# A change to a kernel

A Trainium2 kernel in raw Bass. Each change is traced through the code before it is run; then its result is given, and at the end why.

## The inputs

From the reference program:

~~~python
D_MODEL = 1024
BATCH = 1
SEQ = 256
DEPTH = 1
DEC_BATCH = 8
DEC_SEQ = 8
PAST_LEN = 2048
PAGE_SIZE = 128
N_META = 16
HEAD_DIM = 64
A_WIDTH = D_MODEL // 2
A_HEADS = A_WIDTH // HEAD_DIM
B_WIDTH = D_MODEL // 2
B_HEADS = B_WIDTH // HEAD_DIM
W_LORA = 64
A_LORA = 64
G_LORA = 128
A_PROJ = 3 * A_WIDTH + W_LORA + A_LORA + G_LORA
B_PROJ = 3 * B_WIDTH + B_HEADS
P_TOTAL = A_PROJ + B_PROJ + 2 * D_MODEL
N_GROUPS = 4
EXP_PER_GROUP = 8
N_EXPERTS = N_GROUPS * EXP_PER_GROUP
TOP_K_IN_GROUP = 2
EXPERT_FF = D_MODEL // 4
Q_BLOCK = 128
RMS_EPS = 1e-6
GN_EPS = 64e-5
NEG_INF = -1e30
kernel_name = 'rwkv7_fox_gated_hier_moe_step'
~~~

The reference program's inputs, by name, type and shape:

~~~text
x_prompt: float32 [1, 256, 1024]
x_sample: float32 [8, 8, 1024]
cache_k: float32 [1, 160, 128, 8, 64]
cache_v: float32 [1, 160, 128, 8, 64]
cache_logf: float32 [1, 160, 128, 8]
state_rwkv: float32 [1, 8, 8, 64, 64]
state_shift: float32 [1, 8, 1792]
page_table: int32 [8, 16]
meta_tokens: float32 [16, 1024]
ln1_w: float32 [1, 1024]
w_in: float32 [1, 1024, 5384]
rwkv_mu: float32 [1, 1792]
rwkv_w0: float32 [1, 512]
rwkv_w2: float32 [1, 64, 512]
rwkv_a0: float32 [1, 512]
rwkv_a2: float32 [1, 64, 512]
rwkv_g2: float32 [1, 128, 512]
rwkv_k_k: float32 [1, 512]
rwkv_k_a: float32 [1, 512]
rwkv_r_k: float32 [1, 8, 64]
rwkv_lnx_w: float32 [1, 512]
rwkv_lnx_b: float32 [1, 512]
fox_q_norm: float32 [1, 64]
fox_k_norm: float32 [1, 64]
fox_f_bias: float32 [1, 8]
proj_a: float32 [1, 512, 1024]
proj_b: float32 [1, 512, 1024]
w_out: float32 [1, 1024, 1024]
ln2_w: float32 [1, 1024]
router_grp: float32 [1, 1024, 4]
router_exp: float32 [1, 1024, 32]
exp_w1: float32 [1, 32, 1024, 256]
exp_w3: float32 [1, 32, 1024, 256]
exp_w2: float32 [1, 32, 256, 1024]
ln_f: float32 [1024]
~~~

## The kernel

This version passes the check below. Parts that the changes do not touch are left out, as marked.

~~~python
import math
import concourse.bass as bass
from concourse import mybir
from contextlib import ExitStack
DM, SEQ, NMETA, HD = 1024, 256, 16, 64
DB, DS = 8, 8
PAGE, NPAGES = 128, 16
AW = BW = DM // 2
NH = AW // HD
NPAIR = NH // 2
LORA, GL = 64, 128
AP_ = 3 * AW + 2 * LORA + GL
NG, EPG, FF = 4, 8, 256
NE = NG * EPG
LP = NMETA + SEQ
NS = DB * DS
T = LP + NS
P = 128
KT = DM // P
ROWS = [P, P, T - 2 * P]
NT = len(ROWS)
ATILES = AP_ // P
ZC = 1 + LP + DB * (1 + DS)
TW = NT * P
CH = 16
NCH = LP // CH
# ... lines 27 to 32 stand in the diff
class Chain:
    def __init__(self, eng, sem):
        self.eng, self.sem, self.n, self.at = eng, sem, 0, 0
    def __call__(self, ins):
        ins.then_inc(self.sem, 1)
        self.n += 1
        self.eng.wait_ge(self.sem, self.at + self.n)
class Ring:
    def __init__(self):
        self.fills = [0] * SLOTS
class Space:
    def __init__(self, tensor, lo, hi):
        self.t, self.at, self.hi = tensor, lo, hi
# ... lines 46 to 55 left out
def bc(ap, axis, n):
    shape = list(ap.shape)
    return ap.unsqueeze(axis).broadcast_to(shape[:axis] + [n] + shape[axis:])
def build(nc, A, O):
    f32, i32 = mybir.dt.float32, mybir.dt.int32
    ALU, ACT, AX = mybir.AluOpType, mybir.ActivationFunctionType, mybir.AxisListType
    add, sub, mult, vmax, vmin = ALU.add, ALU.subtract, ALU.mult, ALU.max, ALU.min
    ctx = ExitStack()
    sems = {}
    def S(name):
        if name not in sems:
            sems[name] = nc.alloc_semaphore(name=name)
        return sems[name]
    def retire():
        old = [n for n in sems if not n.startswith("slot_full")]
        nc.clear_and_free_semaphores([sems.pop(n) for n in old])
        nc.all_engine_barrier()
    with ctx:
        NF = 53000
        arena = ctx.enter_context(nc.sbuf_tensor("arena", [P, NF], f32))
        pt_row = ctx.enter_context(nc.sbuf_tensor("pt_row", [1, DB * NPAGES], i32))
# ... lines 77 to 83 stand in the diff
        headones = keep(P)
        tri_tok = keep(P)
        same_head64 = None
        m_st = keep(NT, P)
        m_ts = keep(NT, P)
        m_si = keep(NT, P)
        cm2 = keep(2)
        cm8 = keep(DB)
# ... lines 92 to 103 stand in the diff
        zb = sp1(NT, 3 * BW)
        qkT = sp1(2 * NPAIR, T)
        lf = sp1(NT, NH)
        causal01 = sp1(NT, LP)
        addmask = sp1(NT, LP)
        selneg = sp1(NH, P, parts=NH)
        cT = sp1(LP, parts=NH)
        mark1 = sp1.at
        xt = sp1(NT, DM)
        xn = sp1(NT, DM)
# ... lines 114 to 128 left out
        def page_numbers(sp, s, b):
            return [sp.value_load(pt_row[0:1, bass.ds(b * NPAGES + 4 * (s % 4) + n, 1)], min_val=0,
                                  max_val=A["ck"].shape[0] - 1) for n in range(4)]
        def load_pages(sp, s, pages):
            src = A["ck"] if s < 4 else A["cv"]
            for n in range(4):
                sp.dma_start(slot[s][:, n * BW:(n + 1) * BW],
                             src[bass.ds(pages[n], 1)].rearrange("a p n -> (a p) n")).then_inc(full[s], 16)
        def merge_load(n):
            if n >= 12:
# ... lines 139 to 144 stand in the diff
            @block.sync
            def _(sp):
                sp.dma_start(xt[0:NMETA, 0, :], A["meta"]).then_inc(S("x_in0"), 16)
                sp.dma_start(xt[NMETA:P, 0, :], A["xp"][0:P - NMETA, :]).then_inc(S("x_in0"), 16)
                sp.dma_start(xt[:, 1, :], A["xp"][P - NMETA:2 * P - NMETA, :]).then_inc(S("x_in1"), 16)
                sp.dma_start(xt[0:NMETA, 2, :], A["xp"][2 * P - NMETA:SEQ, :]).then_inc(S("x_in2"), 16)
                sp.dma_start(xt[NMETA:ROWS[2], 2, :], A["xs"]).then_inc(S("x_in2"), 16)
                sp.dma_start(lnb, ln_row[0, :].partition_broadcast(P)).then_inc(S("ln_in"), 16)
                for c, pair in enumerate(zslots):
                    for half, s in enumerate(pair):
                        sp.dma_start(slot[s], A["w_zb"][c, half]).then_inc(full[s], 16)
                for c, s in enumerate(aslots):
                    if s < 6:
                        sp.wait_ge(S("zb_ps"), 3 * (s // 2) + 3)
                    sp.dma_start(slot[s], A["w_za"][c]).then_inc(full[s], 16)
# ... lines 160 to 372 left out
            def _(dve):
# ... lines 374 to 444 left out
                for e in range(2):
                    src = qkT[e * HD:(e + 1) * HD, 0:4, LP:T].rearrange("p g (b t) -> p b g t", b=DB)
# ... lines 447 to 464 left out
        C = len(cases)
        with nc.Block("fox") as block:
            @block.sync
            def _(sp):
                pass
            @block.gpsimd
            def _(pool):
                ch = Chain(pool, S("fox_pool"))
                ch(nc.gpsimd.memset(fq, 0.0))
                start, per = ch.n, 6
# ... lines 475 to 540 left out
            def _(dve):
                ch = Chain(dve, S("fox_dve"))
                dve.sem_inc(S("fo_sb"), 1)
                per = 3 * C
# ... lines 545 to 587 left out
            def _(sp):
                sp.dma_start(lora, A["lora"]).then_inc(S("lora_in"), 16)
            @block.gpsimd
            def _(pool):
                ch = Chain(pool, S("pre_pool"))
                nc.gpsimd.memset(ar, 0.0).then_inc(S("ar_zero"), 1)
                ch(nc.gpsimd.memset(reset, 1.0))
                ch(nc.gpsimd.memset(reset[:, 0:LP:CH], 0.0))
                ch(nc.gpsimd.memset(reset[:, LP:T:DS], 0.0))
                pool.sem_inc(S("reset_ready"), 1)
# ... lines 598 to 710 left out
        half = 2 * 2 * NT * P
# ... lines 712 to 728 left out
        otmp, ut = sp4(T), sp4(P)
# ... lines 730 to 734 left out
        with nc.Block("rwkv_pairs") as block:
# ... lines 736 to 755 left out
            def _(pool):
# ... lines 757 to 759 left out
                start, per = ch.n, 15
# ... lines 761 to 963 left out
            def _(dve):
                ch = Chain(dve, S("pair_dve"))
                per = 12
# ... lines 967 to 1048 left out
            def _(pe):
                for g in range(NPAIR):
                    nc.tensor.matmul(bank[g][:, 0:T], headones, oT(g), start=True, stop=True)\
                        .then_inc(S("om_ps"), 1)
                for g in range(NPAIR):
                    pe.wait_ge(S("osq_ready"), g + 1)
                    nc.tensor.matmul(bank[4 + g][:, 0:T], headones, osq[:, g, :], start=True, stop=True)\
                        .then_inc(S("ov_ps"), 1)
            @block.scalar
            def _(act):
                for g in range(NPAIR):
                    act.wait_ge(S("oc_ready"), g + 1)
                    nc.scalar.activation(osq[:, g, :], oo[:, g, :], ACT.Square).then_inc(S("osq_ready"), 1)
                act.wait_ge(S("ov_ready"), 1)
                nc.scalar.activation(osq, osq, ACT.Sqrt).then_inc(S("ort_ready"), 1)
# ... lines 1064 to 1085 left out
        QC = NH * DS
# ... lines 1087 to 1104 left out
        NEW = 256
# ... lines 1106 to 1109 left out
        with nc.Block("cache") as block:
# ... lines 1111 to 1138 left out
            def _(pool):
# ... lines 1140 to 1148 left out
                start, per = ch.n, 4
# ... lines 1150 to 1161 left out
            def _(pe):
# ... lines 1163 to 1224 left out
                def weigh(b):
# ... lines 1226 to 1261 left out
            def _(act):
# ... lines 1263 to 1272 left out
                def sample(b, first=False):
# ... lines 1274 to 1284 left out
                    for m in range(SC):
                        src = bank[2 + m][0:QC, :] if m < 4 else bank[6][0:QC, NEW:NEW + DS]
                        dst = pp[:, m * G4:(m + 1) * G4] if m < 4 else pp[:, 4 * G4:]
# ... lines 1288 to 1298 left out
            def _(dve):
# ... lines 1300 to 1310 left out
                def softmax(b):
                    def top(m):
                        dve.wait_ge(S("sc_ps"), b * SC + SC + m + 1)
                        src = bank[2 + m][0:QC, :] if m < 4 else bank[6][0:QC, NEW:NEW + DS]
# ... lines 1315 to 1371 left out
        h2 = sp6(NT, DM)
        mark6 = sp6.at
# ... lines 1374 to 1376 left out
        mfills = [fills[s] + 64 * DB for s in range(SLOTS)]
        ND = DM // P
        WO = 12
        with nc.Block("merge") as block:
            @block.sync
            def _(sp):
                sp.dma_start(xt6[0:NMETA, 0, :], A["meta"]).then_inc(S("xr_in"), 16)
                sp.dma_start(xt6[NMETA:P, 0, :], A["xp"][0:P - NMETA, :]).then_inc(S("xr_in"), 16)
                sp.dma_start(xt6[:, 1, :], A["xp"][P - NMETA:2 * P - NMETA, :]).then_inc(S("xr_in"), 16)
                sp.dma_start(xt6[0:NMETA, 2, :], A["xp"][2 * P - NMETA:SEQ, :]).then_inc(S("xr_in"), 16)
                sp.dma_start(xt6[NMETA:ROWS[2], 2, :], A["xs"]).then_inc(S("xr_in"), 16)
                for n in range(SLOTS, WO + 4):
# ... lines 1389 to 1394 stand in the diff
                    pe.wait_ge(full[n % SLOTS], mfills[n % SLOTS] + 16 * (n // SLOTS + 1))
                for d in range(ND):
                    b0 = 4 * (d % 2)
                    n = 3 * (d // 2) + d % 2
                    have(n)
# ... lines 1400 to 1402 left out
                    w = slot[n % SLOTS].rearrange("p (k a n) -> p k a n", k=KT, a=2)
                    for a in range(2):
# ... lines 1405 to 1407 left out
                        mm.then_inc(S("mg_ps"), 1)
# ... lines 1409 to 1430 left out
            def _(act):
                for d in range(ND):
                    b0 = 4 * (d % 2)
                    if d >= 2:
                        act.wait_ge(S("tg_sb"), 2 * (d - 2) + 2)
                    for a, sgx in enumerate((sga, sgb)):
                        act.wait_ge(S("mg_ps"), 4 * d + a + 1)
                        nc.scalar.activation(sgx[:, d % 2, :], bank[b0 + a][:, 0:T], ACT.Sigmoid)\
                            .then_inc(S("sgm_sb"), 1)
            @block.gpsimd
            def _(pool):
                for d in range(ND):
                    pool.wait_ge(S("tg_sb"), 2 * d + 2)
                    nc.gpsimd.tensor_tensor(mT[:, d, :], tga[:, d % 2, :], tgb[:, d % 2, :], add)\
                        .then_inc(S("m_ready"), 1)
            @block.vector
            def _(dve):
                for d in range(ND):
# ... lines 1449 to 1451 left out
                    for a, (sgx, tgx) in enumerate(((sga, tga), (sgb, tgb))):
                        dve.wait_ge(S("sgm_sb"), 2 * d + a + 1)
                        dve.wait_ge(S("mg_ps"), 4 * d + 2 + a + 1)
                        nc.vector.tensor_tensor(tgx[:, d % 2, :], bank[b0 + 2 + a][:, 0:T], sgx[:, d % 2, :], mult)\
                            .then_inc(S("tg_sb"), 1)
                dve.wait_ge(S("xr_in"), 80)
                for i, r in enumerate(ROWS):
                    for half in range(2):
                        c = slice(half * 512, (half + 1) * 512)
# ... lines 1461 to 1503 stand in the diff
                                               pattern=pat, channel_multiplier=m))
                pool.sem_inc(S("rconst"), 1)
            @block.scalar
            def _(act):
                act.wait_ge(S("rz"), 1)
                for i, n in enumerate(ROWS):
                    nc.scalar.activation(jk[0:n, i, :], h2[0:n, i, :], ACT.Square,
# ... lines 1511 to 1513 left out
                for i, n in enumerate(ROWS):
                    act.wait_ge(S("x2T_ps"), 2 * i + 2)
                    nc.scalar.activation(x2T[:, 4:8, i * P:i * P + n],
                                         bank[2 * i + 1][:, :].rearrange("p (k t) -> p k t", k=4)[:, :, 0:n],
                                         ACT.Copy).then_inc(S("x2T_b"), 1)
# ... lines 1519 to 1523 left out
            def _(pe):
                for i, n in enumerate(ROWS):
                    pe.wait_ge(S("x2_ready"), i + 1)
                    for half in range(2):
                        for k in range(4):
                            kk = 4 * half + k
                            mm = nc.tensor.transpose(bank[2 * i + half][:, k * P:k * P + n],
                                                     x2[0:n, i, kk * P:(kk + 1) * P], ident[0:n, 0:n])
# ... lines 1532 to 1534 left out
                pe.wait_ge(S("x2T_b"), 3)
                E_ = NG + NE
                for i, n in enumerate(ROWS):
                    for k in range(KT):
# ... lines 1539 to 1551 stand in the diff
            def _(dve):
                ch = Chain(dve, S("route_dve"))
                TT, TS, STT, TR = (nc.vector.tensor_tensor, nc.vector.tensor_scalar, nc.vector.scalar_tensor_tensor,
                                   nc.vector.tensor_reduce)
                eq = ALU.is_equal
# ... lines 1557 to 1575 left out
                for i, n in enumerate(ROWS):
                    ch(nc.vector.tensor_copy(lg[0:n, i, :], bank[6][0:n, i * (NG + NE):(i + 1) * (NG + NE)]))
                dve.wait_ge(S("rconst"), 1)
                def first(x, m, d, w, oh):
                    ch(TT(w, x, bc(m, 2, x.shape[2]), eq))
                    ch(TT(w, w, bc(d, 1, NT), mult))
                    ch(TR(wm, w, AX.X, vmax))
                    ch(TT(oh, w, bc(wm, 2, x.shape[2]), eq))
                g4 = lg[:, :, 0:NG]
                ch(TR(gm, g4, AX.X, vmax))
                ch(TT(eg, g4, bc(gm, 2, NG), sub))
# ... lines 1587 to 1782 stand in the diff
            def _(sp):
                sp.dma_start(lnb2, ln_row[2, :].partition_broadcast(P)).then_inc(S("lnf_in"), 16)
                sp.wait_ge(S("y_ready"), 1)
                sp.dma_start(O["y_p"][0:P - NMETA, :], x2[NMETA:P, 0, :]).then_inc(S("y_out"), 16)
                sp.wait_ge(S("y_ready"), 2)
                sp.dma_start(O["y_p"][P - NMETA:2 * P - NMETA, :], x2[:, 1, :]).then_inc(S("y_out"), 16)
                sp.wait_ge(S("y_ready"), 3)
                sp.dma_start(O["y_p"][2 * P - NMETA:SEQ, :], x2[0:NMETA, 2, :]).then_inc(S("y_out"), 16)
                sp.dma_start(O["y_s"], x2[NMETA:ROWS[2], 2, :]).then_inc(S("y_out"), 16)
                sp.wait_ge(S("y_out"), 64)
            @block.scalar
            def _(act):
                for i, n in enumerate(ROWS):
                    nc.scalar.activation(jk[0:n, i, :], h2[0:n, i, :], ACT.Square,
                                         accum_out=ss[0:n, i:i + 1]).then_inc(S("ss3"), 1)
                act.wait_ge(S("ms3"), 1)
                nc.scalar.activation(rt, ms, ACT.Sqrt).then_inc(S("rt3"), 1)
            @block.vector
            def _(dve):
                ch = Chain(dve, S("final_dve"))
                dve.wait_ge(S("ss3"), 3)
                nc.vector.tensor_scalar(ms, ss, 1.0 / DM, RMS_EPS, mult, add).then_inc(S("ms3"), 1)
                dve.wait_ge(S("rt3"), 1)
                ch(nc.vector.reciprocal(rstd, rt))
                dve.wait_ge(S("lnf_in"), 16)
                for i, n in enumerate(ROWS):
                    nc.vector.scalar_tensor_tensor(out=x2[0:n, i, :], in0=h2[0:n, i, :], scalar=rstd[0:n, i:i + 1],
                                                   in1=lnb2[0:n, :], op0=mult, op1=mult).then_inc(S("y_ready"), 1)
def kernel(**inputs):
# ... lines 1812 to 1822 left out
    pb = x["proj_b"][0].reshape(4, P, DM // (2 * P), 2, P)
# ... lines 1824 to 1853 left out
    A, O, maps = {}, {}, {}
    for n, a in arrays.items():
        a = _np.ascontiguousarray(a)
        maps["in_" + n] = a
        A[n] = nc.dram_tensor("in_" + n, a.shape, _mybir.dt.from_np(a.dtype), kind="ExternalInput").ap()
    for n, s in outs.items():
        O[n] = nc.dram_tensor("out_" + n, s, _mybir.dt.float32, kind="ExternalOutput").ap()
    A["cn_dram"] = nc.dram_tensor("cn_dram", (NS, NH), _mybir.dt.float32, kind="Internal").ap()
# ... lines 1862 to 1870 left out
~~~

## The check

Each version is built for the chip and then run in the instruction-level simulator with its race detector on. The run must end, and the outputs must be finite and agree with the reference within bounds. A version can fail by a data race, a semaphore race, a deadlock, NaN or inf, wrong values, a read of memory that it has not written, or a refusal by the build. The simulator fills memory that was never written with NaN and refuses most reads of bytes that still belong to an earlier tile. The race detector takes semaphore waits and drains, with what follows from them, as order. Queue order serves between TensorE's matmuls and transposes, except in the row-tile case below; on another engine it does not order a compute instruction's write after an earlier compute instruction's read, whatever the distance. It also counts as data races, when nothing orders them, two engines on one PSUM bank and 32-partition quadrant, reads included; two matmuls from different row tiles of one tiling mode into one bank and quadrant; and two Pool instructions in which different Q7 cores both read or both write the same 16 partitions, the cores being counted from each operand's start partition. A wait on an engine's compute instruction covers its earlier compute instructions. Most reads of SBUF or PSUM bytes last written under another tensor's name are refused, padding included.

## Change 1, to the kernel above

~~~diff
--- before.py
+++ after.py
@@ -27,6 +27,10 @@
 DECAY = math.exp(-0.5)
 RMS_EPS, GN_EPS, NEG = 1e-6, 64e-5, -1e30
 SLOTS, SLOT = 8, 2048
+CAP = 32
+QE = P // CAP
+NQD = NE // QE
+MAXOV = 2 * (T - NMETA) // (CAP + 1)
 MU, W0, A0, KK, KA, RK, LNW, LNB = (0, ATILES, ATILES + 4, ATILES + 8, ATILES + 12, ATILES + 16,
                                     ATILES + 20, ATILES + 24)
 NPRM = ATILES + 28
@@ -77,7 +81,7 @@
         pt_col = ctx.enter_context(nc.sbuf_tensor("pt_col", [P, 1], i32))
         bank = [ctx.enter_context(nc.psum_tensor(f"bank{i}", [P, 512], f32)) for i in range(8)]
         slot = [arena[:, i * SLOT:(i + 1) * SLOT] for i in range(SLOTS)]
-        full = [S(f"slot_full{i}") for i in range(SLOTS)]
+        full = [S(f"slot_full{i}") for i in range(SLOTS + 7)]
         keep = Space(arena, SLOTS * SLOT, NF)
         ident = keep(P)
         ones = keep(P)
@@ -92,12 +96,17 @@
         prm = keep(NPRM)
         lfb = keep(P)
         small = keep(256)
+        mark_x = keep.at
         xnT = keep(KT, T)
         obT = keep(NPAIR, T)
         q_all = keep(DB, NPAIR, 2 * DS)
         knT = keep(NPAIR, NS)
         newmask = keep(DB, NH, DS, parts=DS)
         base = keep.at
+        tail = NF - 4 * SLOT
+        wslot = slot + [arena[:, base + i * SLOT:base + (i + 1) * SLOT] for i in range(3)]
+        wslot += [arena[:, tail + i * SLOT:tail + (i + 1) * SLOT] for i in range(4)]
+        assert 3 * SLOT <= ATILES * ZC + NPAIR * T
         ln_row = A["ln_rows"]
         sp1 = Space(arena, base, NF)
         za = sp1(ATILES, ZC)
@@ -139,6 +148,9 @@
                 return A["w_out"][n - 12]
             dd, part = divmod(n, 3)
             return A["w_proj"][dd] if part == 2 else A["w_gate"][2 * dd + part]
+        def expert_load(sp, q, part, j):
+            s = QE * part + j
+            sp.dma_start(wslot[s], A["w_exp"][QE * q + j, part]).then_inc(full[s], 16)
         zslots = [(0, 1), (2, 3), (4, 5)]
         aslots = [6, 7, 0, 1, 2, 3, 4]
         with nc.Block("proj") as block:
@@ -1389,6 +1401,10 @@
                     dd, part = divmod(n - SLOTS, 3)
                     sp.wait_ge(S("mg_ps"), 8 * dd + (2, 6, 8)[part])
                     sp.dma_start(slot[n % SLOTS], merge_load(n)).then_inc(full[n % SLOTS], 16)
+                for j in range(QE):
+                    dd, part = divmod(SLOTS + j, 3)
+                    sp.wait_ge(S("mg_ps"), 8 * dd + (2, 6, 8)[part])
+                    expert_load(sp, 0, 0, j)
             @block.tensor
             def _(pe):
                 def have(n):
@@ -1461,43 +1477,45 @@
                         dve.wait_ge(S("ho_ps"), 2 * i + half + 1)
                         nc.vector.tensor_tensor(h2[0:r, i, c], bank[2 * i + half][0:r, :], xt6[0:r, i, c], add)
         retire()
-        sp7 = Space(arena, mark6, NF)
+        sp7 = Space(arena, mark6, tail)
         x2 = sp7(NT, DM)
         x2T = xnT
         lnb2 = sp7(DM)
         wr = sp7(KT, NG + NE)
         lg = sp7(NT, NG + NE)
         desc = sp7(EPG)
-        iop = sp7(8)
         iot = sp7(P)
         tokmask = sp7(NT)
         ohg, w4, eg = (sp7(NT, NG) for _ in range(3))
         el = sp7(NT, NG, EPG)
         sel, sel2, w8, oh1, oh2, cw = (sp7(NT, EPG) for _ in range(6))
-        gm, gs, gp, m1, m2, wm, e12, wa, wb, dest, dtmp = (sp7(NT) for _ in range(11))
-        cnt = sp7(NT, NG)
-        tot, nb, nbt = sp7(NG), sp7(NG), sp7(NG)
-        pb = sp7(NG + 1)
-        gop, gopt = sp7(8), sp7(8)
+        gm, gs, gp, m1, m2, wm, e12, wa, wb, dtmp = (sp7(NT) for _ in range(10))
+        pick1, pick2, pick, wexp, posm, dov = (sp7(NT, NG, EPG) for _ in range(6))
+        dest = sp7(2, NT)
+        tot, novf, novt, pbi, one32 = (sp7(NE) for _ in range(5))
+        gop = sp7(MAXOV)
+        gcmp = sp7(MAXOV, NE)
         mark7 = sp7.at
         ss, ms, rt, rstd = (small[:, i * NT:(i + 1) * NT] for i in range(4))
         jk = sp7(NT, DM)
         np_i = ctx.enter_context(nc.sbuf_tensor("np_i", [1, 1], i32))
-        gop_i = ctx.enter_context(nc.sbuf_tensor("gop_i", [1, 8], i32))
-        MAXPASS = NG + (T - NMETA) // P
+        gop_i = ctx.enter_context(nc.sbuf_tensor("gop_i", [1, MAXOV], i32))
         with nc.Block("route") as block:
             @block.sync
             def _(sp):
                 sp.dma_start(lnb2, ln_row[1, :].partition_broadcast(P)).then_inc(S("ln2_in"), 16)
                 sp.dma_start(wr, A["w_r"]).then_inc(S("wr_in"), 16)
+                for part in (1, 2):
+                    for j in range(QE):
+                        expert_load(sp, 0, part, j)
             @block.gpsimd
             def _(pool):
                 ch = Chain(pool, S("route_pool"))
                 for i in range(8):
                     ch(nc.gpsimd.memset(desc[:, i:i + 1], float(EPG - i)))
-                    ch(nc.gpsimd.memset(iop[:, i:i + 1], float(i)))
                 ch(nc.gpsimd.iota(iot, pattern=[[1, P]], base=0, channel_multiplier=0,
                                   allow_small_or_imprecise_dtypes=True))
+                ch(nc.gpsimd.memset(one32, 1.0))
                 ch(nc.gpsimd.memset(tokmask, 1.0))
                 for pat, b, m in (([[P, NT]], -NMETA, 1), ([[-P, NT]], T - 1, -1)):
                     ch(nc.gpsimd.affine_select(out=tokmask, in_=tokmask, compare_op=ALU.is_ge, fill=0.0, base=b,
@@ -1539,13 +1557,14 @@
                         mm = nc.tensor.matmul(bank[6][0:n, i * E_:(i + 1) * E_], x2T[:, k, i * P:i * P + n], wr[:, k, :],
                                               start=(k == 0), stop=(k == KT - 1))
                 mm.then_inc(S("lg_ps"), 1)
-                pe.wait_ge(S("ohg_ready"), 1)
+                pe.wait_ge(S("pick_ready"), 1)
+                fe = lambda i: pick[:, i].rearrange("p g e -> p (g e)")
                 for i in range(NT):
                     for k in range(i + 1):
-                        nc.tensor.matmul(bank[7][:, i * NG:(i + 1) * NG], tri_tok if k == i else ones, ohg[:, k, :],
+                        nc.tensor.matmul(bank[7][:, i * NE:(i + 1) * NE], tri_tok if k == i else ones, fe(k),
                                          start=(k == 0), stop=(k == i))
                 for k in range(NT):
-                    mm = nc.tensor.matmul(bank[7][:, NT * NG:(NT + 1) * NG], ones, ohg[:, k, :],
+                    mm = nc.tensor.matmul(bank[7][:, NT * NE:(NT + 1) * NE], ones, fe(k),
                                           start=(k == 0), stop=(k == NT - 1))
                 mm.then_inc(S("cnt_ps"), 1)
             @block.vector
@@ -1587,196 +1606,329 @@
                 dve.sem_inc(S("eg_in"), 1)
                 first(g4, gm, desc[:, EPG - NG:EPG], w4, ohg)
                 ch(TT(ohg, ohg, bc(tokmask, 2, NG), mult))
-                dve.sem_inc(S("ohg_ready"), 1)
-                dve.wait_ge(S("eg_out"), 1)
-                ch(TR(gs, eg, AX.X, add))
-                ch(nc.vector.reciprocal(gp, gs))
                 ch(TT(el, lg[:, :, NG:].rearrange("p i (g e) -> p i g e", g=NG), bc(ohg, 3, EPG), mult))
                 ch(TR(sel, el.rearrange("p i g e -> p i e g"), AX.X, add))
                 ch(TR(m1, sel, AX.X, vmax))
                 first(sel, m1, desc, w8, oh1)
                 ch(STT(out=sel2, in0=oh1, scalar=NEG, in1=sel, op0=mult, op1=add))
                 ch(TR(m2, sel2, AX.X, vmax))
-                first(sel2, m2, desc, w8, oh2)
                 ch(TT(e12, m2, m1, sub))
                 dve.sem_inc(S("e12_in"), 1)
+                first(sel2, m2, desc, w8, oh2)
+                ch(TT(pick1, bc(ohg, 3, EPG), bc(oh1, 2, NG), mult))
+                ch(TT(pick2, bc(ohg, 3, EPG), bc(oh2, 2, NG), mult))
+                ch(TT(pick, pick1, pick2, add))
+                dve.sem_inc(S("pick_ready"), 1)
+                dve.wait_ge(S("eg_out"), 1)
+                ch(TR(gs, eg, AX.X, add))
+                ch(nc.vector.reciprocal(gp, gs))
                 dve.wait_ge(S("e12_out"), 1)
                 ch(TS(wa, e12, 1.0, None, add))
                 ch(nc.vector.reciprocal(wa, wa))
                 ch(TT(wa, wa, gp, mult))
                 ch(TT(wb, wa, e12, mult))
                 ch(TT(cw, oh1, bc(wa, 2, EPG), mult))
-                ch(TT(oh2, oh2, bc(wb, 2, EPG), mult))
-                ch(TT(cw, cw, oh2, add))
+                ch(TT(w8, oh2, bc(wb, 2, EPG), mult))
+                ch(TT(cw, cw, w8, add))
+                ch(TT(wexp, bc(ohg, 3, EPG), bc(cw, 2, NG), mult))
                 dve.wait_ge(S("cnt_ps"), 1)
-                ch(nc.vector.tensor_copy(cnt, bank[7][:, 0:NT * NG].rearrange("p (i g) -> p i g", g=NG)))
-                ch(nc.vector.tensor_copy(tot, bank[7][:, NT * NG:(NT + 1) * NG]))
-                ch(TS(nb, tot, 0.0, None, ALU.is_gt))
+                ch(STT(out=posm, in0=bank[7][:, 0:NT * NE].rearrange("p (i g e) -> p i g e", i=NT, g=NG), scalar=1.0,
+                       in1=pick, op0=add, op1=mult))
+                ch(TS(posm, posm, -1.0, None, add))
+                ch(nc.vector.tensor_copy(tot, bank[7][:, NT * NE:(NT + 1) * NE]))
+                ch(TS(novf, tot, float(CAP), None, ALU.is_gt))
                 for k in range(1, NT):
-                    ch(TS(nbt, tot, float(k * P), None, ALU.is_gt))
-                    ch(TT(nb, nb, nbt, add))
-                ch(nc.vector.memset(pb[:, 0:1], 0.0))
-                for k in range(NG):
-                    ch(TT(pb[:, k + 1:k + 2], pb[:, k:k + 1], nb[:, k:k + 1], add))
-                ch(TS(gop, iop, pb[:, 1:2], None, ALU.is_ge))
-                for k in range(2, NG):
-                    ch(TS(gopt, iop, pb[:, k:k + 1], None, ALU.is_ge))
-                    ch(TT(gop, gop, gopt, add))
+                    ch(TS(novt, tot, float(CAP + k * P), None, ALU.is_gt))
+                    ch(TT(novf, novf, novt, add))
+                ch(nc.vector.tensor_tensor_scan(pbi, one32, novf, 0.0, mult, add))
+                ch(TT(gcmp, bc(pbi, 1, MAXOV), bc(iot[:, 0:MAXOV], 2, NE), ALU.is_le))
+                ch(TR(gop, gcmp, AX.X, add))
+                ch(TS(gop, gop, float(NE - 1), None, vmin))
                 ch(nc.vector.tensor_copy(gop_i[:, :], gop[0:1, :]))
-                ch(nc.vector.tensor_copy(np_i[:, :], pb[0:1, NG:NG + 1]))
-                ch(TS(pb[:, 0:NG], pb[:, 0:NG], float(P), 1.0, mult, add))
-                ch(TT(cnt, cnt, bc(pb[:, 0:NG], 1, NT), add))
-                ch(TT(cnt, cnt, ohg, mult))
-                ch(TR(dest, cnt, AX.X, add))
+                ch(TS(novt, pbi, 1.0, None, vmax))
+                ch(nc.vector.tensor_copy(np_i[:, :], novt[0:1, NE - 1:NE]))
+                ch(TT(novf, pbi, novf, sub))
+                ch(TS(novf, novf, float(P), 1.0 - CAP, mult, add))
+                fp = lambda a: a.rearrange("p i g e -> p i (g e)")
+                ch(TS(dov, posm, float(CAP), None, ALU.is_ge))
+                ch(TT(fp(el), fp(posm), bc(novf, 1, NT), add))
+                ch(TT(dov, dov, el, mult))
+                for n, pk in enumerate((pick1, pick2)):
+                    ch(TT(el, dov, pk, mult))
+                    ch(TR(dest[:, n, :], fp(el), AX.X, add))
                 ch(TS(dest, dest, -1.0, None, add))
         retire()
-        sp8 = Space(arena, mark7, NF)
-        gsel = sp8(NT, P)
-        gT = sp8(NT, P)
-        xg = sp8(KT, P)
-        cwg = sp8(EPG)
-        sig, hid = sp8(2, FF), sp8(2, FF)
-        hT = sp8(2, 2, P)
-        yg = sp8(DM)
-        zrow = sp8(512, parts=1)
-        EH = EPG // 2
-        wfull = lambda j, part: S(f"w_full{j}{part}")
+        sp8 = Space(arena, mark7, tail)
+        gsel = sp8(NQD, NT, P)
+        gselw = sp8(2, NT, P)
+        otmp = sp8(NT, P)
+        sp9 = Space(arena, mark_x, base)
+        xg = sp9(2, KT, P)
+        gT = sp9(NT, P)
+        sig, hid = sp9(FF), sp9(FF)
+        hT = sp9(2, P)
+        yg = sp9(DM)
+        osel, oselw = (sp9(NT, P) for _ in range(2))
+        ofull = full[12:15]
+        ow = wslot[12:15]
+        efills = [mfills[s] + 32 if s < SLOTS else 0 for s in range(3 * QE)]
+        OVQ = 3
+        used = ("w13a_used", "w13b_used", "w2_used")
+        ybank = (0, 1, 2, 3, 6, 7)
         with nc.Block("moe") as block:
             @block.sync
             def _(sp):
-                n_pass = sp.value_load(np_i[0:1, 0:1], min_val=1, max_val=MAXPASS)
-                with sp.Fori(0, n_pass) as p:
-                    grp = sp.value_load(gop_i[0:1, bass.ds(p, 1)], min_val=0, max_val=NG - 1)
-                    with sp.Fori(0, EH) as e2:
-                        for part in range(3):
-                            for j in range(2):
-                                t = p * EH + e2
-                                sp.wait_ge(S("y_ps" if part == 2 else "h_ps"), t * 2 + j + 1)
-                                sp.dma_start(slot[3 * j + part],
-                                             A["w_exp"][bass.ds(grp * EPG + e2 * 2 + j, 1), part]
-                                             .rearrange("a p n -> (a p) n")).then_inc(wfull(j, part), 16)
-            @block.gpsimd
-            def _(pool):
-                nc.gpsimd.memset(zrow, 0.0).then_inc(S("zrow"), 1)
+                for q in range(1, NQD):
+                    for part in range(3):
+                        sp.wait_ge(S(used[part]), q)
+                        for j in range(QE):
+                            expert_load(sp, q, part, j)
+                    if q == OVQ - 1:
+                        n_pass = sp.value_load(np_i[0:1, 0:1], min_val=1, max_val=MAXOV)
+                        with sp.Fori(0, n_pass) as p:
+                            e = sp.value_load(gop_i[0:1, bass.ds(p, 1)], min_val=0, max_val=NE - 1)
+                            sp.wait_ge(S("o_free"), p + 1)
+                            for part in range(3):
+                                sp.dma_start(ow[part], A["w_exp"][bass.ds(e, 1), part]
+                                             .rearrange("a p n -> (a p) n")).then_inc(ofull[part], 16)
             @block.tensor
             def _(pe):
-                pe.sem_inc(S("h_ps"), 2)
-                pe.sem_inc(S("y_ps"), 2)
-                pe.wait_ge(S("zrow"), 1)
-                n_pass = pe.value_load(np_i[0:1, 0:1], min_val=1, max_val=MAXPASS)
-                with pe.Fori(0, n_pass) as p:
-                    pe.wait_ge(S("gsel_ready"), p + 1)
-                    pe.wait_ge(S("hacc"), p + 1)
+                pe.sem_inc(S("o_free"), 1)
+                def gather(dst, lhs_sel, name):
                     for half in range(2):
                         for k in range(4):
                             kk = 4 * half + k
                             for i in range(NT):
                                 mm = nc.tensor.matmul(bank[half][:, k * P:(k + 1) * P], x2[:, i, kk * P:(kk + 1) * P],
-                                                      gsel[:, i, :], start=(i == 0), stop=(i == NT - 1))
-                        mm.then_inc(S("xg_ps"), 1)
+                                                      lhs_sel[:, i, :], start=(i == 0), stop=(i == NT - 1))
+                        mm.then_inc(S(name), 1)
+                def gather_quad(q):
+                    pe.wait_ge(S("gsel_ready"), q + 1)
+                    if q:
+                        pe.wait_ge(S("xg_sb"), 2 * q)
+                    gather(xg[:, q % 2], gsel[:, q], "xg_ps")
+                def hidden(q):
+                    pe.wait_ge(S("xg_sb"), 2 * q + 2)
+                    if q:
+                        pe.wait_ge(S("hid_ready"), q)
+                    for k in range(KT):
+                        part = k // 4
+                        for j in range(QE):
+                            s = QE * part + j
+                            if k % 4 == 0:
+                                pe.wait_ge(full[s], efills[s] + 16 * (q + 1))
+                            mm = nc.tensor.matmul(bank[2][j * CAP:(j + 1) * CAP, :],
+                                                  xg[:, q % 2, k, j * CAP:(j + 1) * CAP],
+                                                  wslot[s][:, (k % 4) * 512:(k % 4 + 1) * 512],
+                                                  start=(k == 0), stop=(k == KT - 1))
+                        if k % 4 == 3:
+                            mm.then_inc(S(used[part]), 1)
+                def scatter(q):
+                    pe.wait_ge(S("gT_sb"), q + 1)
+                    pe.wait_ge(S("yg_sb"), 2 * q + 2)
                     for i in range(NT):
-                        mm = nc.tensor.transpose(bank[6][:, i * P:(i + 1) * P], gsel[:, i, :], ident)
+                        for half in range(2):
+                            m = 6 * q + 2 * i + half
+                            if i:
+                                pe.wait_ge(S("hacc"), m - 1)
+                            nc.tensor.matmul(bank[6 + half][:, :], gT[:, i, :], yg[:, half * 512:(half + 1) * 512],
+                                             start=True, stop=True).then_inc(S("ys_ps"), 1)
+                def outputs(q):
+                    pe.wait_ge(S("hid_ready"), q + 1)
+                    if q:
+                        pe.wait_ge(S("hT_sb"), q)
+                    for f in range(2):
+                        mm = nc.tensor.transpose(bank[3][:, f * P:(f + 1) * P], hid[:, f * P:(f + 1) * P], ident)
+                    mm.then_inc(S("hT_ps"), 1)
+                    pe.wait_ge(S("hT_sb"), q + 1)
+                    if q:
+                        pe.wait_ge(S("yg_sb"), 2 * q)
+                    for half in range(2):
+                        for f in range(2):
+                            for j in range(QE):
+                                s = 2 * QE + j
+                                if half == 0 and f == 0:
+                                    pe.wait_ge(full[s], efills[s] + 16 * (q + 1))
+                                mm = nc.tensor.matmul(bank[4 + half][j * CAP:(j + 1) * CAP, :],
+                                                      hT[:, f, j * CAP:(j + 1) * CAP],
+                                                      wslot[s][:, f * DM + half * 512:f * DM + (half + 1) * 512],
+                                                      start=(f == 0), stop=(f == 1))
+                        mm.then_inc(S("y_ps"), 1)
+                    mm = None
+                    pe.wait_ge(S("gw_ready"), q + 1)
+                    if q:
+                        pe.wait_ge(S("hacc"), 6 * q)
+                    for i in range(NT):
+                        mm = nc.tensor.transpose(bank[6][:, i * P:(i + 1) * P], gselw[:, q % 2, i, :], ident)
                     mm.then_inc(S("gT_ps"), 1)
-                    pe.wait_ge(S("xg_sb"), p * 2 + 2)
+                def overflow(p):
+                    pe.wait_ge(S("o_gsel"), p + 1)
+                    gather(xg[:, 0], osel, "o_xg_ps")
                     for i in range(NT):
-                        mm = nc.tensor.matmul(bank[7][:, 0:EPG], gsel[:, i, :], cw[:, i, :],
-                                              start=(i == 0), stop=(i == NT - 1))
-                    mm.then_inc(S("cwg_ps"), 1)
+                        mm = nc.tensor.transpose(bank[6][:, i * P:(i + 1) * P], oselw[:, i, :], ident)
+                    mm.then_inc(S("o_gT_ps"), 1)
+                    pe.wait_ge(S("o_xg_sb"), p * 2 + 2)
+                    for k in range(KT):
+                        if k % 4 == 0:
+                            pe.wait_ge(ofull[k // 4], p * 16 + 16)
+                        mm = nc.tensor.matmul(bank[2][:, :], xg[:, 0, k, :],
+                                              ow[k // 4][:, (k % 4) * 512:(k % 4 + 1) * 512],
+                                              start=(k == 0), stop=(k == KT - 1))
+                    mm.then_inc(S("o_h_ps"), 1)
+                    pe.wait_ge(S("o_hid"), p + 1)
+                    for f in range(2):
+                        mm = nc.tensor.transpose(bank[3][:, f * P:(f + 1) * P], hid[:, f * P:(f + 1) * P], ident)
+                    mm.then_inc(S("o_hT_ps"), 1)
+                    pe.wait_ge(S("o_hT_sb"), p + 1)
+                    pe.wait_ge(ofull[2], p * 16 + 16)
                     for half in range(2):
-                        nc.tensor.matmul(bank[4 + half][:, :], zrow[0:1, 0:P], zrow, start=True, stop=False,
-                                         skip_group_check=True)
-                    with pe.Fori(0, EH) as e2:
-                        t = p * EH + e2
-                        for j in range(2):
-                            pe.wait_ge(S("hid_ready"), t * 2 + j + 1)
-                            for k in range(KT):
-                                if k % 4 == 0:
-                                    pe.wait_ge(wfull(j, k // 4), t * 16 + 16)
-                                mm = nc.tensor.matmul(bank[j][:, :], xg[:, k, :],
-                                                      slot[3 * j + k // 4][:, (k % 4) * 512:(k % 4 + 1) * 512],
-                                                      start=(k == 0), stop=(k == KT - 1))
-                            mm.then_inc(S("h_ps"), 1)
-                        for j in range(2):
-                            pe.wait_ge(S("hid_ready"), t * 2 + j + 3)
-                            for f in range(2):
-                                mm = nc.tensor.transpose(bank[2 + j][:, f * P:(f + 1) * P],
-                                                         hid[:, j, f * P:(f + 1) * P], ident)
-                            mm.then_inc(S("hT_ps"), 1)
-                            pe.wait_ge(S("hT_sb"), t * 2 + j + 1)
-                            pe.wait_ge(wfull(j, 2), t * 16 + 16)
-                            for half in range(2):
-                                for f in range(2):
-                                    mm = nc.tensor.matmul(bank[4 + half][:, :], hT[:, j, f, :],
-                                                          slot[3 * j + 2][:, f * DM + half * 512:f * DM + (half + 1) * 512],
-                                                          start=False, stop=False, skip_group_check=True)
-                            mm.then_inc(S("y_ps"), 1)
-                    pe.wait_ge(S("gT_sb"), p + 1)
-                    pe.wait_ge(S("yg_sb"), p * 2 + 2)
-                    for i, r in enumerate(ROWS):
+                        for f in range(2):
+                            mm = nc.tensor.matmul(bank[4 + half][:, :], hT[:, f, :],
+                                                  ow[2][:, f * DM + half * 512:f * DM + (half + 1) * 512],
+                                                  start=(f == 0), stop=(f == 1))
+                        mm.then_inc(S("o_y_ps"), 1)
+                    pe.wait_ge(S("o_gT_sb"), p + 1)
+                    pe.wait_ge(S("o_yg_sb"), p * 2 + 2)
+                    for i in range(NT):
                         for half in range(2):
-                            nc.tensor.matmul(bank[(0, 1, 2, 3, 6, 7)[2 * i + half]][:, :], gT[:, i, :],
+                            nc.tensor.matmul(bank[ybank[2 * i + half]][:, :], gT[:, i, :],
                                              yg[:, half * 512:(half + 1) * 512],
-                                             start=True, stop=True).then_inc(S("ys_ps"), 1)
+                                             start=True, stop=True).then_inc(S("o_ys_ps"), 1)
+                    pe.wait_ge(S("o_done"), p + 1)
+                    pe.sem_inc(S("o_free"), 1)
+                gather_quad(0)
+                for q in range(NQD):
+                    hidden(q)
+                    if q not in (OVQ - 1, NQD - 1):
+                        gather_quad(q + 1)
+                    if q not in (0, OVQ):
+                        scatter(q - 1)
+                    outputs(q)
+                    if q == OVQ - 1:
+                        scatter(q)
+                        pe.wait_ge(S("hacc"), 6 * q + 6)
+                        n_pass = pe.value_load(np_i[0:1, 0:1], min_val=1, max_val=MAXOV)
+                        with pe.Fori(0, n_pass) as p:
+                            overflow(p)
+                        gather_quad(q + 1)
+                scatter(NQD - 1)
             @block.scalar
             def _(act):
-                n_pass = act.value_load(np_i[0:1, 0:1], min_val=1, max_val=MAXPASS)
-                with act.Fori(0, n_pass) as p:
+                def halves(src, dst, wait, done, v):
                     for half in range(2):
-                        act.wait_ge(S("xg_ps"), p * 2 + half + 1)
-                        nc.scalar.activation(xg[:, 4 * half:4 * half + 4, :].rearrange("p k s -> p (k s)"),
-                                             bank[half][:, :], ACT.Copy).then_inc(S("xg_sb"), 1)
-                    act.wait_ge(S("gT_ps"), p + 1)
+                        act.wait_ge(S(wait), v + half + 1)
+                        nc.scalar.activation(dst(half), bank[src + half][:, :], ACT.Copy).then_inc(S(done), 1)
+                xgh = lambda b: lambda half: xg[:, b, 4 * half:4 * half + 4, :].rearrange("p k s -> p (k s)")
+                ygh = lambda half: yg[:, half * 512:(half + 1) * 512]
+                def quad_xg(q):
+                    if q >= 2:
+                        act.wait_ge(S(used[1]), q - 1)
+                    halves(0, xgh(q % 2), "xg_ps", "xg_sb", 2 * q)
+                def overflow(p):
+                    halves(0, xgh(0), "o_xg_ps", "o_xg_sb", p * 2)
+                    act.wait_ge(S("o_gT_ps"), p + 1)
+                    nc.scalar.activation(gT, bank[6][:, 0:NT * P].rearrange("p (i t) -> p i t", i=NT), ACT.Copy)\
+                        .then_inc(S("o_gT_sb"), 1)
+                    act.wait_ge(S("o_h_ps"), p + 1)
+                    nc.scalar.activation(sig, bank[2][:, 0:FF], ACT.Sigmoid).then_inc(S("o_sig"), 1)
+                    act.wait_ge(S("o_hT_ps"), p + 1)
+                    nc.scalar.activation(hT.rearrange("p f t -> p (f t)"), bank[3][:, 0:FF], ACT.Copy)\
+                        .then_inc(S("o_hT_sb"), 1)
+                    halves(4, ygh, "o_y_ps", "o_yg_sb", p * 2)
+                quad_xg(0)
+                for q in range(NQD):
+                    act.wait_ge(S(used[1]), q + 1)
+                    if q:
+                        act.wait_ge(S("hid_ready"), q)
+                    nc.scalar.activation(sig, bank[2][:, 0:FF], ACT.Sigmoid).then_inc(S("sig_ready"), 1)
+                    if q not in (OVQ - 1, NQD - 1):
+                        quad_xg(q + 1)
+                    act.wait_ge(S("hT_ps"), q + 1)
+                    if q:
+                        act.wait_ge(S("y_ps"), 2 * q)
+                    nc.scalar.activation(hT.rearrange("p f t -> p (f t)"), bank[3][:, 0:FF], ACT.Copy)\
+                        .then_inc(S("hT_sb"), 1)
+                    if q:
+                        act.wait_ge(S("ys_ps"), 6 * q)
+                    halves(4, ygh, "y_ps", "yg_sb", 2 * q)
+                    act.wait_ge(S("gT_ps"), q + 1)
                     nc.scalar.activation(gT, bank[6][:, 0:NT * P].rearrange("p (i t) -> p i t", i=NT), ACT.Copy)\
                         .then_inc(S("gT_sb"), 1)
-                    with act.Fori(0, EH) as e2:
-                        t = p * EH + e2
-                        for j in range(2):
-                            act.wait_ge(S("h_ps"), t * 2 + j + 3)
-                            nc.scalar.activation(sig[:, j, :], bank[j][:, 0:FF], ACT.Sigmoid).then_inc(S("sig_ready"), 1)
-                        for j in range(2):
-                            act.wait_ge(S("hT_ps"), t * 2 + j + 1)
-                            nc.scalar.activation(hT[:, j].rearrange("p f t -> p (f t)"), bank[2 + j][:, 0:FF], ACT.Copy)\
-                                .then_inc(S("hT_sb"), 1)
-                    act.wait_ge(S("y_ps"), p * EPG + EPG + 2)
-                    for half in range(2):
-                        nc.scalar.activation(yg[:, half * 512:(half + 1) * 512], bank[4 + half][:, :], ACT.Copy)\
-                            .then_inc(S("yg_sb"), 1)
+                    if q == OVQ - 1:
+                        act.wait_ge(S("ys_ps"), 6 * q + 6)
+                        n_pass = act.value_load(np_i[0:1, 0:1], min_val=1, max_val=MAXOV)
+                        with act.Fori(0, n_pass) as p:
+                            overflow(p)
+                        quad_xg(q + 1)
             @block.vector
             def _(dve):
                 ch = Chain(dve, S("moe_dve"))
-                dve.sem_inc(S("hacc"), 1)
-                dve.sem_inc(S("hid_ready"), 2)
-                n_pass = dve.value_load(np_i[0:1, 0:1], min_val=1, max_val=MAXPASS)
-                per = 3 + 6
-                dve.sem_inc(S("dest_ready"), 1)
-                with dve.Fori(0, n_pass) as p:
-                    ch.n, ch.at = 0, p * per
-                    dve.wait_ge(S("dest_ready"), p + 1)
-                    for i in range(NT):
-                        ch(nc.vector.tensor_scalar(gsel[:, i, :], iot, dest[:, i:i + 1], None, ALU.is_equal))
+                flat = lambda a, e4: a.rearrange("p i g e -> p i (g e)")[:, :, e4]
+                def select(q):
+                    e4 = slice(QE * q, QE * (q + 1))
+                    v = gsel[:, q].rearrange("p i (e s) -> p i e s", e=QE)
+                    ch(nc.vector.tensor_tensor(v, bc(bc(iot[:, 0:CAP], 1, QE), 1, NT), bc(flat(posm, e4), 3, CAP),
+                                               ALU.is_equal))
                     dve.sem_inc(S("gsel_ready"), 1)
-                    dve.wait_ge(S("cwg_ps"), p + 1)
-                    nc.vector.tensor_copy(cwg, bank[7][:, 0:EPG]).then_inc(S("cwg_sb"), 1)
-                    dve.wait_ge(S("cwg_sb"), p + 1)
-                    nc.vector.tensor_scalar(dest, dest, float(-P), None, add).then_inc(S("dest_ready"), 1)
-                    with dve.Fori(0, EH) as e2:
-                        t = p * EH + e2
-                        for j in range(2):
-                            dve.wait_ge(S("sig_ready"), t * 2 + j + 1)
-                            nc.vector.scalar_tensor_tensor(out=hid[:, j, :], in0=bank[j][:, 0:FF],
-                                                           scalar=cwg[:, bass.ds(e2 * 2 + j, 1)], in1=sig[:, j, :],
-                                                           op0=mult, op1=mult).then_inc(S("silu"), 1)
-                            dve.wait_ge(S("silu"), t * 2 + j + 1)
-                            nc.vector.tensor_tensor(hid[:, j, :], hid[:, j, :], bank[j][:, FF:2 * FF], mult)\
-                                .then_inc(S("hid_ready"), 1)
+                def weigh(q):
+                    e4 = slice(QE * q, QE * (q + 1))
+                    v = gsel[:, q].rearrange("p i (e s) -> p i e s", e=QE)
+                    vw = gselw[:, q % 2].rearrange("p i (e s) -> p i e s", e=QE)
+                    if q >= 2:
+                        dve.wait_ge(S("gT_ps"), q - 1)
+                    ch(nc.vector.tensor_tensor(vw, v, bc(flat(wexp, e4), 3, CAP), mult))
+                    dve.sem_inc(S("gw_ready"), 1)
+                def accumulate(q):
+                    if q:
+                        dve.wait_ge(S("hacc"), 6 * q)
                     for i, r in enumerate(ROWS):
                         for half in range(2):
                             c = slice(half * 512, (half + 1) * 512)
-                            dve.wait_ge(S("ys_ps"), p * 6 + 2 * i + half + 1)
+                            dve.wait_ge(S("ys_ps"), 6 * q + 2 * i + half + 1)
+                            nc.vector.tensor_tensor(h2[0:r, i, c], h2[0:r, i, c], bank[6 + half][0:r, :], add)\
+                                .then_inc(S("hacc"), 1)
+                def overflow(p):
+                    for i in range(NT):
+                        ch(nc.vector.tensor_scalar(osel[:, i, :], iot, dest[:, 0, i:i + 1], None, ALU.is_equal))
+                        ch(nc.vector.tensor_scalar(otmp[:, i, :], iot, dest[:, 1, i:i + 1], None, ALU.is_equal))
+                    ch(nc.vector.tensor_tensor(oselw, osel, bc(wa, 2, P), mult))
+                    ch(nc.vector.tensor_tensor(osel, osel, otmp, add))
+                    ch(nc.vector.tensor_tensor(otmp, otmp, bc(wb, 2, P), mult))
+                    ch(nc.vector.tensor_tensor(oselw, oselw, otmp, add))
+                    dve.sem_inc(S("o_gsel"), 1)
+                    ch(nc.vector.tensor_scalar(dest, dest, float(-P), None, add))
+                    dve.wait_ge(S("o_sig"), p + 1)
+                    ch(nc.vector.tensor_tensor(hid, bank[2][:, 0:FF], sig, mult))
+                    nc.vector.tensor_tensor(hid, hid, bank[2][:, FF:2 * FF], mult).then_inc(S("o_hid"), 1)
+                    for i, r in enumerate(ROWS):
+                        for half in range(2):
+                            c = slice(half * 512, (half + 1) * 512)
+                            dve.wait_ge(S("o_ys_ps"), p * 6 + 2 * i + half + 1)
                             ch(nc.vector.tensor_tensor(h2[0:r, i, c], h2[0:r, i, c],
-                                                       bank[(0, 1, 2, 3, 6, 7)[2 * i + half]][0:r, :], add))
-                    dve.sem_inc(S("hacc"), 1)
-                    assert ch.n == per, ch.n
+                                                       bank[ybank[2 * i + half]][0:r, :], add))
+                    dve.sem_inc(S("o_done"), 1)
+                for q in range(NQD):
+                    select(q)
+                for q in range(NQD):
+                    weigh(q)
+                    dve.wait_ge(S("sig_ready"), q + 1)
+                    if q:
+                        dve.wait_ge(S("hT_ps"), q)
+                    ch(nc.vector.tensor_tensor(hid, bank[2][:, 0:FF], sig, mult))
+                    nc.vector.tensor_tensor(hid, hid, bank[2][:, FF:2 * FF], mult).then_inc(S("hid_ready"), 1)
+                    if q not in (0, OVQ):
+                        accumulate(q - 1)
+                    if q == OVQ - 1:
+                        accumulate(q)
+                        dve.wait_ge(S("hacc"), 6 * q + 6)
+                        n_pass = dve.value_load(np_i[0:1, 0:1], min_val=1, max_val=MAXOV)
+                        before, per = ch.n, 18
+                        with dve.Fori(0, n_pass) as p:
+                            ch.n, ch.at = 0, p * per + before
+                            overflow(p)
+                            assert ch.n == per, ch.n
+                        ch.at, ch.n = n_pass * per + before, 0
+                accumulate(NQD - 1)
         retire()
         with nc.Block("final") as block:
             @block.sync
~~~

### Trace

1. The diff, hunk by hunk.
 - Constants: CAP=32, QE=4, NQD=8, MAXOV = 2*320//33 = 19.
 - `full` grows from 8 to 15 semaphores, `slot_full8` to `slot_full14`.
 - `mark_x`, `tail` = 53000-8192 = 44808, and `wslot`: 8 old slots, 3 at `base`, 4 at `tail`.
 - `expert_load`: slot `QE*part+j`, semaphore `full[s]`.
 - merge: four more loads into slots 0-3 behind `mg_ps`.
 - route: sp7 ends at `tail`, new tiles (`pick*`, `wexp`, `posm`, `dov`, `gcmp`), loads into wslot 4-11, counts in bank 7 per expert, new DVE arithmetic.
 - moe: rewritten on sync, tensor, scalar and vector; the Pool body goes; eight quads of four experts plus a dynamic overflow loop.

2. Merge loads. Is slot j free when expert weights arrive? Slots 0-3 last hold n=8..11. `divmod(SLOTS + j, 3)` gives (2,2), (3,0), (3,1), (3,2), so the waits on `mg_ps` are 24, 26, 30, 32. Column block d gives four increments and 8*4=32 in all. Gate n=9 serves d=6, whose gate matmuls end at 26; n=10 ends at 30; the projection n=11 ends at 32. Each wait meets the last reader of its slot. The semaphore values agree: each slot sees two merge fills, +32, and `efills` is `mfills[s] + 32` for s<8 and 0 above.

3. Route loads. Slots 4-7 held w_out, used in merge, and `retire()` puts a barrier between. Slots 8-10 lie at `base` to `base`+6144, within 14*345+4*336 = 6174 words as the assert says. What else lives there after merge depends on the start of sp6, which is left out. Slot 11 is at `tail`, above sp7's limit.

4. Space. sp9 runs from `mark_x` to `base`: xnT 2688, obT 1344, q_all 512, knT 256, newmask 512, together 5312 words. It holds xg 2048, gT 384, sig 256, hid 256, hT 256, yg 1024, two selectors 768: 4992. That fits, and x2T (in xnT) is not read in moe. sp8 needs 3072+768+384 = 4224 from mark7. The start of mark6 rests on omitted lines, so the total cannot be formed.

5. Route arithmetic. `bank[7]` uses (3+1)*32 = 128 columns, groups run one after another on PE, and `cnt_ps` covers them. `posm` = (count+1)*pick-1 reads one PSUM tensor and one SBUF tensor, which is legal on VectorE. Unpicked entries become -1 and match no slot number. `tensor_tensor_scan` over [P,32] takes `one32`, which Pool fills before `rconst`, and DVE waits on `rconst`. `gop` is clipped to 31 and the pass count raised to at least 1. This closes.

6. Hidden matmuls. For each k, four matmuls write `bank[2][j*32:(j+1)*32, :]` with K=128. The groups interleave in one bank. Does `start` of one clear another? The Trainium skill's PSUM page says the cleared region is the bank times the quadrants written, so the four quadrants are independent. They are column tiles of one row tile, which may share a bank. No fault here.

7. Moe weight stream. Sync for q=1..7 does `sp.wait_ge(S(used[part]), q)` for part 0, 1, 2, with `used = ("w13a_used", "w13b_used", "w2_used")`. Who increments each? In `hidden`: `if k % 4 == 3: mm.then_inc(S(used[part]), 1)` with `part = k // 4` and k<8, so part is 0 or 1. Hidden(0) brings `w13a_used` and `w13b_used` to 1.

8. Does anything increment `w2_used`? The W2 slots are read in `outputs`; its increments are `hT_ps`, then `mm.then_inc(S("y_ps"), 1)` once per half, then `mm = None`, then `gT_ps` on the transposes. `scatter` increments `ys_ps`; `gather` increments `xg_ps` or `o_xg_ps`; `overflow` has only `o_` names. Scalar uses `used[1]` as a wait only. Vector and sync never raise it. Pool has no body in this block. Semaphore `w2_used` therefore stays at 0, and it is not one of the `slot_full` names; whatever a prior block named, this name appears only in the tuple.

9. Run it. Sync at q=1: part 0 passes after hidden(0) and issues slots 0-3; part 1 likewise for slots 4-7; part 2 waits for `w2_used` >= 1, which never comes. PE: hidden(0), gather_quad(1), outputs(0) with `full[8..11]` >= 16, met by the route loads. Then hidden(1) with the fresh slots 0-7, where the waits `efills + 32` are met. Then gather_quad(2), scatter(0), outputs(1): `pe.wait_ge(full[8], 0 + 16*2)`. Only the blocked sync loads give that second 16. PE stops, with ACT waiting on `y_ps` and DVE on later counts.

10. Is there an earlier fault on the way to that point? Bank 2 at q=0: ACT waits `used[1]` >= 1, DVE waits `sig_ready` before reading, and hidden(1) waits `hid_ready` 1. Bank 6: transposes of q=0, ACT's copy raises `gT_sb`, scatter(0) waits for it; outputs(1) would wait `hacc` 6. hT: ACT waits `y_ps` 2q before rewriting. gT and yg: ACT waits `ys_ps` 6q. xg buffer 1 is new at q=1, and buffer 0 is rewritten for q=2 only behind `w13b_used` >= 1. gselw alternates between two halves. hid is rewritten behind `hT_ps` q. None of these shows an unordered pair.

11. Overflow, briefly: 6+4+1+1+6 = 18 chained instructions equals `per`, and the loop comes only after q=2, which is not reached.

12. Weighing. The missing producer of `w2_used` is certain on every schedule and every input: the sync queue stops at q=1, part 2, and PE stops at the W2 wait of outputs(1). Residual doubt lies in the omitted space lines, which could only bring a refusal or an overlap earlier. The forecast is a hang in the moe block.

Verdict before the run: it deadlocks (chance of passing: 3 in 100).

### Result

The version deadlocked.

~~~text
DeadlockException: Deadlock detected!
simulate(): machine quiescent with 43 timeline(s) still parked — deadlock:
  core 0 I-5828: parked on SemWait { wait: SyncWait { sync_type: semaphore, id: 117, ant_name: Some("w2_used"), wait_mode: sem_ge_imm, wait_value: Some(1), wait_reg: None }, receive_overhead_ns: 0 }
  core 0 I-6179: parked on SemWait { wait: SyncWait { sync_type: semaphore, id: 108, ant_name: Some("slot_full8"), wait_mode: sem_ge_imm, wait_value: Some(32), wait_reg: None }, receive_overhead_ns: 29 }
  core 0 I-6973: parked on SemWait { wait: SyncWait { sync_type: semaphore, id: 125, ant_name: Some("y_ps"), wait_mode: sem_ge_imm, wait_value: Some(3), wait_reg: None }, receive_overhead_ns: 8 }
[cut]
~~~

## Trying a fix

Steps 7 to 9 found this: nothing raises `w2_used`, so sync parks at 1, the tensor queue at `slot_full8` 32 and scalar at `y_ps` 3. Part 2 needs a signal after the last W2 read; `y_ps` already gives that, two per quad.

~~~diff
--- before.py
+++ after.py
@@ -1674,5 +1674,5 @@
         efills = [mfills[s] + 32 if s < SLOTS else 0 for s in range(3 * QE)]
         OVQ = 3
-        used = ("w13a_used", "w13b_used", "w2_used")
+        used = ("w13a_used", "w13b_used", "y_ps")
         ybank = (0, 1, 2, 3, 6, 7)
         with nc.Block("moe") as block:
@@ -1681,5 +1681,5 @@
                 for q in range(1, NQD):
                     for part in range(3):
-                        sp.wait_ge(S(used[part]), q)
+                        sp.wait_ge(S(used[part]), 2 * q if part == 2 else q)
                         for j in range(QE):
                             expert_load(sp, q, part, j)
~~~

The second `y_ps` increment of quad q-1 sits on its last W2 matmul, so a wait for 2*q frees slots 8 to 11. The next increment needs the reloaded weights and is ordered after that wait. No count changes elsewhere. Everything from `outputs(1)` on, with the overflow loop and its registers, now runs for the first time; its waits look ordered, but a hidden race or wrong value remains possible. Chance of passing: 84 in 100.

The patched version passed the check.

The patched version passed the simulator's check and was not run on a chip. The patch cures the fault: each W2 refill now waits for the last W2 matmul of the quad before. It gives up only the separate name `w2_used`, and no load or overlap of the change. Waiting for `gT_ps` at q would also order the refill, but later than needed, since those transposes follow the W2 matmuls.

## Why change 1 failed

The rule, that a wait needs a producer, comes from the code. The Trainium skill's page on debugging hangs lists an unsatisfiable set of semaphore waits as a cause, so a chip would hang as well (not run). Before the change, part 2 waited on `y_ps`, which the tensor queue raised on the last W2 matmul of each expert after an initial `pe.sem_inc(S("y_ps"), 2)`.

The trace in hindsight. The forecast was right, by the right cause. Steps 7 and 8 decided it by going through the moe block engine by engine and finding no increment of `w2_used`. Step 9 gave the stop points of sync and PE, and named ACT's wait on `y_ps` without its value.

Steps 3 and 4 left the start of sp6 and mark6 to omitted lines. The patched version keeps that layout and passed, so the build and the simulator accept it. Step 10's orderings and step 11's overflow count of 18, which the failing run did not reach in full, also stand in the patched version.

To carry over. When a rewrite gates slot refills through a tuple of semaphore names indexed by part, list for each name the instruction that increments it and the range of the index at that line. Here the waiting loop ran over three parts and the incrementing loop over two. The same holds for any semaphore wait: the increments that do not themselves depend on it must reach its value. The wait became `2 * q` when the name became `y_ps`, which rises twice per quad.
